# Tail of the message-passing kernel: FP8 view of the unpacked counts as matmul weights, reordered ACT and VectorE work, index loads moved to the sync queue

A Trainium2 kernel in Tile, reviewed for correctness before it was run.

## The reference

~~~python
import numpy as np
def setup_inputs():
    N, E, D = 512, 65536, 1024
    return {
        "features": np.random.randn(N, D).astype(np.float32),
        "src": np.random.randint(0, N, size=(E,)).astype(np.int64),
        "dst": np.random.randint(0, N, size=(E,)).astype(np.int64),
        "w": np.random.randn(D, D).astype(np.float32),
    }
def reference(features, src, dst, w):
    N, D = features.shape
    src_feat = features[src]
    msg = src_feat @ w
    out = np.zeros((N, D), dtype=np.float32)
    np.add.at(out, dst, msg)
    return out.astype(np.float32)
import numpy as _np_drawn
_drawn = setup_inputs
def setup_inputs():
    _np_drawn.random.seed(125018694)
    return _drawn()
~~~

## The kernel before

This version passed the check below.

~~~python
from contextlib import ExitStack
import concourse.bass as bass
import concourse.tile as tile
from concourse import bass_utils, mybir
from concourse._compat import with_exitstack
FP = mybir.dt.float32
FPH = mybir.dt.float16
BF = mybir.dt.bfloat16
I32 = mybir.dt.int32
U32 = mybir.dt.uint32
I16 = mybir.dt.int16
U8 = mybir.dt.uint8
F8 = mybir.dt.float8e5
ALU = mybir.AluOpType
ACTF = mybir.ActivationFunctionType
P = 128
N_NODES = 512
D = 1024
E = 65536
NCOLS = E // P
XCOLS = NCOLS + 2
CHUNKS = [40, 64, 112, 104, 88, 66, 40]
FIRST = 2
CMAX = max(CHUNKS)
LAST = 2
LANES = 8
WORD_BITS = (0x1F3 << 9) | 0x1DF
@with_exitstack
def kernel_body(
    ctx: ExitStack,
    tc: tile.TileContext,
    features: bass.AP,
    src: bass.AP,
    dst: bass.AP,
    w: bass.AP,
    out: bass.AP,
):
    nc = tc.nc
    N, Dm = features.shape
    E_ = src.shape[0]
    assert (N, Dm, E_) == (N_NODES, D, E), (N, Dm, E_)
    NS = N // P
    ND = Dm // P
    assert sum(CHUNKS) == XCOLS
    sb = ctx.enter_context(tc.tile_pool(name="mp_sb", bufs=1))
    psum = ctx.enter_context(tc.tile_pool(name="mp_psum", bufs=7, space=bass.MemoryType.PSUM))
    psum1 = ctx.enter_context(tc.tile_pool(name="mp_psum1", bufs=1, space=bass.MemoryType.PSUM))
    ring_ctx = tc.tile_pool(name="mp_ring", bufs=2)
    ring = ring_ctx.__enter__()
    ctx.enter_context(tc.manual_schedule())
    vec, act, pe, pool = nc.vector, nc.scalar, nc.tensor, nc.gpsimd
    src_raw = sb.tile([P, XCOLS, 2], I32, name="src_raw")
    dst_raw = sb.tile([P, XCOLS, 2], I32, name="dst_raw")
    src_v = src.rearrange("(p j) -> p j", p=P).bitcast(I32).rearrange("p (j t) -> p j t", t=2)
    dst_v = dst.rearrange("(p j) -> p j", p=P).bitcast(I32).rearrange("p (j t) -> p j t", t=2)
    starts = [sum(CHUNKS[:t]) for t in range(len(CHUNKS))]
    c0, ca = CHUNKS[0], starts[FIRST]
    nc.sync.dma_start(src_raw[:, 0:ca, :], src_v[:, 0:ca, :])
    act.dma_start(dst_raw[:, 0:ca, :], dst_v[:, 0:ca, :])
    ident = sb.tile([P, P], FPH, name="ident")
    blank = sb.tile([P, 512], FPH, name="blank")
    ones = sb.tile([P, CHUNKS[0]], I32, name="ones")
    top = sb.tile([P, 1], FP, name="top")
    vec.memset(blank[:], 0.0)
    vec.memset(ident[:], 1.0)
    vec.memset(ones[:], 1)
    vec.memset(top[:], 158.0 * 8388608.0)
    vec.memset(src_raw[:, NCOLS:XCOLS, :], -1)
    vec.memset(dst_raw[:, NCOLS:XCOLS, :], 0)
    f_sb = sb.tile([P, NS, D], FPH, name="f_sb")
    f_v = features.rearrange("(a i j) d -> i a j d", a=32, i=NS, j=4)
    pool.dma_start(f_sb[:, 0, :], f_v[0])
    pool.affine_select(ident[:], ident[:], pattern=[[-1, P]], compare_op=ALU.is_equal,
                       fill=0.0, base=0, channel_multiplier=1)
    for i in range(1, NS):
        pool.dma_start(f_sb[:, i, :], f_v[i])
    w_sb = sb.tile([P, ND, D], FPH, name="w_sb")
    w_v = w.rearrange("(m p) d -> p m d", p=P)
    pool.dma_start(w_sb[:, 0:4, 0:512], w_v[:, 0:4, 0:512])
    pool.dma_start(src_raw[:, ca:NCOLS, :], src_v[:, ca:, :])
    pool.dma_start(dst_raw[:, ca:NCOLS, :], dst_v[:, ca:, :])
    pool.dma_start(w_sb[:, 4:8, 0:512], w_v[:, 4:8, 0:512])
    pool.dma_start(w_sb[:, :, 512:D], w_v[:, :, 512:D])
    u_t = sb.tile([P, XCOLS], I32, name="u_t")
    sh_t = sb.tile([P, XCOLS], I32, name="sh_t")
    e_t = sb.tile([P, XCOLS], I32, name="e_t")
    v_t = sb.tile([P, XCOLS], I32, name="v_t")
    vs_t = sb.tile([P, XCOLS], I32, name="vs_t")
    vd_t = sb.tile([P, CHUNKS[0]], I32, name="vd_t")
    wi_t = sb.tile([P, XCOLS], I32, name="wi_t")
    dl_t = sb.tile([P, CHUNKS[0]], I32, name="dl_t")
    kx_t = sb.tile([P, XCOLS, 4], I32, name="kx_t")
    lx_t = sb.tile([P, CHUNKS[0], 4], I32, name="lx_t")
    dk_t = sb.tile([P, XCOLS], I32, name="dk_t")
    z_t = sb.tile([P, CMAX, 4], I32, name="z_t")
    far_t = sb.tile([P, CMAX, LANES], FP, name="far_t")
    bits_t = sb.tile([P, CMAX, LANES], I32, name="bits_t")
    pack_t = sb.tile([P, NCOLS], I32, name="pack_t")
    pair_t = sb.tile([P, NCOLS // 2], I32, name="pair_t")
    m_t = sb.tile([P, NCOLS // 2], I32, name="m_t")
    def codes(a, b):
        s, d = src_raw[:, a:b, 0], dst_raw[:, a:b, 0]
        vec.tensor_scalar(u_t[:, a:b], d, 1, 16, op0=ALU.logical_shift_right, op1=ALU.bitwise_and)
        vec.scalar_tensor_tensor(u_t[:, a:b], s, 12, u_t[:, a:b],
                                 op0=ALU.bitwise_and, op1=ALU.bitwise_or)
        act.activation(v_t[:, a:b], u_t[:, a:b], ACTF.Copy, bias=36.0, scale=3.0)
        vec.tensor_scalar(sh_t[:, a:b], s, 3, 3, op0=ALU.bitwise_and, op1=ALU.logical_shift_left)
        if a == 0:
            vec.tensor_scalar(e_t[:, 0:c0], d[:, 0:c0], 31, None, op0=ALU.bitwise_and)
            vec.tensor_scalar(e_t[:, c0:b], d[:, c0:b], 0x1DF, None, op0=ALU.bitwise_and)
        else:
            vec.tensor_scalar(e_t[:, a:b], d, 0x1DF, None, op0=ALU.bitwise_and)
    def values(a, b):
        if a == 0:
            vec.tensor_tensor(vd_t[:], ones[:], e_t[:, 0:c0], op=ALU.logical_shift_left)
        vec.tensor_tensor(vs_t[:, a:b], v_t[:, a:b], sh_t[:, a:b], op=ALU.logical_shift_left)
    def find_pairs(a, b):
        vec.scalar_tensor_tensor(pack_t[:, a:b], src_raw[:, a:b, 0], 9, dst_raw[:, a:b, 0],
                                 op0=ALU.logical_shift_left, op1=ALU.bitwise_or)
        act.activation(m_t[:, a // 2:b // 2], pack_t[:, a + 1:b:2], ACTF.Copy, bias=8388608.0)
        pr = pair_t[:, a // 2:b // 2]
        vec.tensor_tensor(pr, pack_t[:, a:b:2], pack_t[:, a + 1:b:2], op=ALU.bitwise_xor)
        vec.tensor_scalar(pr, pr, WORD_BITS, None, op0=ALU.bitwise_and)
    def part_pairs(a, b):
        odd = vs_t[:, a + 1:b:2]
        vec.scalar_tensor_tensor(odd, pair_t[:, a // 2:b // 2], 0, odd,
                                 op0=ALU.not_equal, op1=ALU.mult)
    def take_out():
        mf = sb.tile([P, 1], FP, name="mf")
        mi = mf.bitcast(I32)
        vec.scalar_tensor_tensor(m_t[:], pair_t[:], 0, m_t[:], op0=ALU.is_equal, op1=ALU.mult,
                                 accum_out=mf[:])
        vec.tensor_scalar(src_raw[:, NCOLS:NCOLS + 1, 0], mi[:], 9, 0x258000,
                          op0=ALU.logical_shift_right, op1=ALU.bitwise_xor)
        vec.tensor_scalar(dst_raw[:, NCOLS:NCOLS + 1, 0], mi[:], 511, None,
                          op0=ALU.bitwise_and)
    def lanes(to, key, x, k):
        act.activation(key, x, ACTF.Copy, bias=-(0.5 - 0.5 ** (k + 1)), scale=0.5 ** k)
        for l in range(0, LANES, 2):
            act.activation(to[:, :, l // 2], key, ACTF.Copy,
                           bias=-float(l + 65536 * (l + 1)), scale=65537.0)
    def s_lanes(a, b):
        lanes(kx_t[:, a:b], wi_t[:, a:b], src_raw[:, a:b, 0], 4)
    def d_lanes(a, b):
        lanes(lx_t[:, a:b], dl_t[:, a:b], dst_raw[:, a:b, 0], 6)
    def d_words(a, b):
        n = b - a
        act.activation(dk_t[:, a:b], e_t[:, a:b], ACTF.Copy, bias=-240.0)
        for l in range(0, LANES, 2):
            act.activation(z_t[:, :n, l // 2], dk_t[:, a:b], ACTF.Copy, scale=-65537.0,
                           bias=(64.0 * l + 31 - 240) * 65537 + 65536 * 65)
        act.activation(far_t[:, :n], z_t[:, :n].bitcast(I16), ACTF.Abs)
        act.activation(bits_t[:, :n], far_t[:, :n], ACTF.Relu, scale=-8388608.0, bias=top[:])
        xo = ring.tile([P, CMAX, LANES], I32, name="xo", tag="xo")
        act.activation(xo[:, :n].bitcast(U32), bits_t[:, :n].bitcast(FP), ACTF.Copy)
        return xo
    cpack_ps = psum1.tile([P, 256], FP, name="cpack_ps", padded_shape=[P, 512])
    def onehots(a, n, xo=None):
        b = a + n
        so = ring.tile([P, CMAX, 32], I32, name="so", tag="so")
        do = ring.tile([P, CMAX, 64], I32, name="do", tag="do")
        if xo is None:
            xo = ring.tile([P, CMAX, LANES], I32, name="xo", tag="xo")
            vec.scalar_tensor_tensor(
                xo[:, :n, :], lx_t[:, a:b].bitcast(I16), 0,
                vd_t[:, a:b].unsqueeze(2).broadcast_to([P, n, LANES]),
                op0=ALU.is_equal, op1=ALU.mult)
        kx = kx_t[:, a:b].bitcast(I16)
        vsb = vs_t[:, a:b].unsqueeze(2).broadcast_to([P, n, LANES])
        for p in range(32 // LANES):
            vec.scalar_tensor_tensor(
                so[:, :n, p * LANES:(p + 1) * LANES], kx, p * LANES, vsb,
                op0=ALU.is_equal, op1=ALU.mult)
        for k in range(8):
            o = do[:, :n, k * LANES:(k + 1) * LANES]
            if k <= 6:
                vec.tensor_scalar(o, xo[:, :n, :], 6 - k, 0x40404040,
                                  op0=ALU.logical_shift_left, op1=ALU.bitwise_and)
            else:
                vec.tensor_scalar(o, xo[:, :n, :], 1, 0x40404040,
                                  op0=ALU.logical_shift_right, op1=ALU.bitwise_and)
        return so, do
    def count(a, n, so, do):
        for c in range(0, n, 2):
            pe.matmul(
                cpack_ps[:],
                so[:, c:c + 2, :].bitcast(F8),
                do[:, c:c + 2, :].bitcast(F8),
                start=(a + c == 0),
                stop=(a + c == XCOLS - 2),
                perf_mode=mybir.MatmulPerfMode.DoubleRow,
                skip_group_check=True,
            )
    def idle(n):
        idle_ps = psum.tile([P, 512], FP, name="idle_ps", tag="ps")
        for _ in range(n):
            pe.matmul(idle_ps[:], blank[:, 0:P], blank[:], start=True, stop=True)
    ft_sb = sb.tile([P, ND, NS, P], FPH, name="ft_sb")
    fw_sb = sb.tile([P, NS, D], FPH, name="fw_sb")
    def transposes(i):
        t_ps = psum.tile([P, ND, P], FPH, name="t_ps", tag="ps")
        for m in range(ND):
            pe.transpose(t_ps[:, m, :], f_sb[:, i, m * P:(m + 1) * P], ident[:])
        act.copy(ft_sb[:, :, i, :], t_ps[:])
    p_ps = {}
    def project(h, i, m0=0, m1=ND):
        if m0 == 0:
            p_ps[h, i] = psum.tile([P, 512], FP, name="p_ps", tag="ps")
        for m in range(m0, m1):
            pe.matmul(p_ps[h, i][:], ft_sb[:, m, i, :], w_sb[:, m, h * 512:(h + 1) * 512],
                      start=(m == 0), stop=(m == ND - 1))
    def keep(h, i):
        act.copy(fw_sb[:, i, h * 512:(h + 1) * 512], p_ps[h, i][:])
    s_lanes(0, c0)
    d_lanes(0, c0)
    codes(0, ca)
    find_pairs(0, ca)
    values(0, ca)
    part_pairs(0, ca)
    s_lanes(c0, ca)
    spans = [(a, a + n) for a, n in zip(starts, CHUNKS)]
    xos = {1: d_words(*spans[1])}
    idle(15)
    transposes(0)
    idle(4)
    transposes(1)
    idle(4)
    transposes(2)
    so, do = onehots(0, c0)
    count(0, c0, so, do)
    transposes(3)
    so, do = onehots(c0, ca - c0, xos[1])
    s_lanes(*spans[2])
    find_pairs(ca, NCOLS)
    take_out()
    codes(ca, XCOLS)
    xos[2] = d_words(*spans[2])
    s_lanes(*spans[3])
    values(ca, XCOLS)
    part_pairs(ca, NCOLS)
    for i in range(NS):
        project(0, i, 0, 4)
    count(c0, ca - c0, so, do)
    for i in range(NS):
        project(0, i, 4, ND)
        keep(0, i)
    xos[3] = d_words(*spans[3])
    for i in range(NS - 1):
        if i == 2:
            s_lanes(*spans[4])
        project(1, i)
        keep(1, i)
    project(1, NS - 1, 0, LAST)
    s_lanes(spans[5][0], XCOLS)
    for t in range(FIRST, len(CHUNKS)):
        so, do = onehots(starts[t], CHUNKS[t], xos[t])
        if t + 2 < len(CHUNKS):
            xos[t + 2] = d_words(*spans[t + 2])
        count(starts[t], CHUNKS[t], so, do)
    project(1, NS - 1, LAST, ND)
    ring_ctx.__exit__(None, None, None)
    late = ctx.enter_context(tc.tile_pool(name="mp_late", bufs=1))
    cp_i = late.tile([P, 2, P], I32, name="cp_i")
    fld = late.tile([P, 4, NS, P], I32, name="fld")
    ct_sb = late.tile([P, 4, NS, P], FPH, name="ct_sb")
    accs = late.tile([P, 8], FP, name="accs")
    cp_v = cpack_ps.rearrange("p (b h lj) -> p h b lj", b=8, h=2)
    out_v = out.rearrange("(h l c r) d -> h c r l d", h=2, l=4, c=2)
    quarters = [(0, 0), (1, 0), (0, 1), (1, 1)]
    mx_i = late.tile([P, 1], I32, name="mx_i")
    s1 = late.tile([P, 1], FP, name="s1")
    one_f = late.tile([P, 1], FP, name="one_f")
    lost = late.tile([1, 1], I32, name="lost")
    junk = late.tile([P, NS * P], FPH, name="junk")
    o_ps = {}
    def convert(lh):
        vec.tensor_scalar(cp_i[:, lh].rearrange("p (b lj) -> p b lj", b=8), cp_v[:, lh],
                          32.0, None, op0=ALU.mult)
    def fields(q):
        jd, lh = quarters[q]
        for i in range(NS):
            vec.tensor_scalar(fld[:, q, i, :].rearrange("p (j b l) -> p j b l", j=4, b=8),
                              cp_i[:, lh].rearrange("p (b l j) -> p j b l", b=8, l=4),
                              3 * (i + 4 * jd), 7,
                              op0=ALU.logical_shift_right, op1=ALU.bitwise_and)
    def cast(q):
        act.activation(ct_sb[:, q], fld[:, q], ACTF.Copy, accum_out=accs[:, q:q + 1])
    def product(q, a, b):
        o_ps[q, a] = psum.tile([P, b - a], FP, name="o_ps", tag="ps", padded_shape=[P, 512])
        for i in range(NS):
            pe.matmul(o_ps[q, a][:], ct_sb[:, q, i, :], fw_sb[:, i, a:b],
                      start=(i == 0), stop=(i == NS - 1))
    def deliver(eng, q, a, b, queue=nc.sync):
        jd, lh = quarters[q]
        o = late.tile([P, b - a], FP, name=f"o{q}_{a}")
        (act.copy if eng is act else vec.tensor_copy)(o[:], o_ps[q, a][:])
        queue.dma_start(out_v[lh, jd][:, :, a:b], o[:])
    vec.memset(one_f[:], 1.0)
    convert(0)
    fields(0)
    for i in range(NS):
        act.copy(ct_sb[:, 0, i, :], fld[:, 0, i, :])
    keep(1, NS - 1)
    product(0, 0, 512)
    product(0, 512, D)
    fields(1)
    cast(1)
    act.activation(junk[:], ct_sb[:, 0], ACTF.Copy, accum_out=accs[:, 0:1])
    product(1, 0, 512)
    product(1, 512, D)
    deliver(vec, 0, 0, 512)
    deliver(act, 0, 512, D)
    convert(1)
    fields(2)
    cast(2)
    product(2, 0, 512)
    product(2, 512, D)
    deliver(vec, 1, 0, 512)
    deliver(act, 1, 512, D)
    fields(3)
    cast(3)
    vec.tensor_reduce(mx_i[:], cp_i[:], axis=mybir.AxisListType.XY, op=ALU.max)
    vec.tensor_scalar(accs[:, 4:5], mx_i[:], float(1 << 24), -4194304.0,
                      op0=ALU.is_ge, op1=ALU.mult)
    deliver(vec, 2, 0, 512)
    vec.tensor_reduce(s1[:], accs[:, 0:5], axis=mybir.AxisListType.X, op=ALU.add)
    product(3, 0, 512)
    product(3, 512, 768)
    product(3, 768, D)
    deliver(act, 2, 512, D)
    deliver(vec, 3, 0, 512)
    deliver(act, 3, 512, 768, act)
    deliver(vec, 3, 768, D)
    sum_ps = psum.tile([1, 1], FP, name="sum_ps", tag="ps", padded_shape=[P, 512])
    pe.matmul(sum_ps[:], s1[:], one_f[:], start=True, stop=True)
    vec.tensor_scalar(lost[:], sum_ps[:], float(E), None, op0=ALU.not_equal)
    flag = nc.values_load(lost[0:1, 0:1], min_val=0, max_val=1)
    with tc.If(flag > 0):
        general_path(tc, psum, features, w, out, src_raw, dst_raw)
def general_path(tc, psum, features, w, out, src_raw, dst_raw):
    nc = tc.nc
    vec, pe = nc.vector, nc.tensor
    NS, ND = N_NODES // P, D // P
    with tc.tile_pool(name="gp_sb", bufs=1) as gp:
        f32 = gp.tile([P, NS, D], FP, name="gp_f")
        nc.gpsimd.dma_start(f32[:], features.rearrange("(i p) d -> p i d", p=P))
        w32 = gp.tile([P, ND, D], FP, name="gp_w")
        nc.gpsimd.dma_start(w32[:], w.rearrange("(m p) d -> p m d", p=P))
        iota = gp.tile([P, N_NODES], FP, name="gp_iota")
        row = gp.tile([P, 1], FP, name="gp_row")
        vec.memset(iota[:], 1.0)
        vec.memset(row[:], -1.0)
        vec.tensor_tensor_scan(iota[:], iota[:], iota[:], row[:], op0=ALU.mult, op1=ALU.add)
        ks = gp.tile([P, NCOLS], FP, name="gp_ks")
        kd = gp.tile([P, NCOLS], FP, name="gp_kd")
        vec.tensor_copy(ks[:], src_raw[:, 0:NCOLS, 0])
        vec.tensor_copy(kd[:], dst_raw[:, 0:NCOLS, 0])
        zero = gp.tile([P, N_NODES], BF, name="gp_zero")
        vec.memset(zero[:], 0.0)
        c_ps = [psum.tile([P, N_NODES], FP, name=f"gp_c{i}", tag="ps") for i in range(NS)]
        for i in range(NS):
            pe.matmul(c_ps[i][:], zero[:, 0:P], zero[:], start=True, stop=False,
                      skip_group_check=True)
        so = gp.tile([P, N_NODES], BF, name="gp_so")
        do = gp.tile([P, N_NODES], BF, name="gp_do")
        with tc.For_i(0, NCOLS, 1) as c:
            vec.tensor_scalar(so[:], iota[:], ks[:, bass.ds(c, 1)], None, op0=ALU.is_equal)
            vec.tensor_scalar(do[:], iota[:], kd[:, bass.ds(c, 1)], None, op0=ALU.is_equal)
            for i in range(NS):
                pe.matmul(c_ps[i][:], so[:, i * P:(i + 1) * P], do[:], start=False, stop=False,
                          skip_group_check=True)
        for i in range(NS):
            pe.matmul(c_ps[i][:], zero[:, 0:P], zero[:], start=False, stop=True,
                      skip_group_check=True)
        c32 = gp.tile([P, NS, N_NODES], FP, name="gp_c32")
        for i in range(NS):
            vec.tensor_copy(c32[:, i, :], c_ps[i][:])
        at32 = gp.tile([P, ND * N_NODES], FP, name="gp_at")
        with tc.For_i(0, ND, 1) as m:
            a_ps = psum.tile([P, N_NODES], FP, name="gp_aps", tag="ps")
            fm = gp.tile([P, NS, P], FP, name="gp_fm")
            vec.tensor_copy(fm[:], f32[:, :, bass.ds(m * P, P)])
            for i in range(NS):
                pe.matmul(a_ps[:], fm[:, i, :], c32[:, i, :],
                          start=(i == 0), stop=(i == NS - 1))
            vec.tensor_copy(at32[:, bass.ds(m * N_NODES, N_NODES)], a_ps[:])
        at_v = at32.rearrange("p (m n) -> p m n", m=ND)
        with tc.For_i(0, N_NODES, P) as r:
            ar = gp.tile([P, ND, P], FP, name="gp_ar")
            vec.tensor_copy(ar[:], at_v[:, :, bass.ds(r, P)])
            for h in range(2):
                o_ps = psum.tile([P, 512], FP, name="gp_ops", tag="ps")
                for m in range(ND):
                    pe.matmul(o_ps[:], ar[:, m, :],
                              w32[:, m, h * 512:(h + 1) * 512],
                              start=(m == 0), stop=(m == ND - 1))
                o_sb = gp.tile([P, 512], FP, name="gp_o")
                vec.tensor_copy(o_sb[:], o_ps[:])
                nc.gpsimd.dma_start(out[bass.ds(r, P), h * 512:(h + 1) * 512], o_sb[:])
_INS = ['features', 'src', 'dst', 'w']
_OUTS = [((512, 1024), 'float32')]
def kernel(**inputs):
    import numpy as _np
    import concourse.bacc as _bacc
    import concourse.tile as _tile
    from concourse import mybir as _mybir
    from concourse.bass_utils import run_bass_kernel_spmd as _run
    nc = _bacc.Bacc("TRN2", target_bir_lowering=False, num_devices=1)
    arrays, args = {}, []
    for name in _INS:
        a = _np.ascontiguousarray(inputs[name])
        if a.dtype.kind in "iu":
            a = a.astype(_np.int64)
        arrays[f"in_{name}_dram"] = a
        args.append(nc.dram_tensor(f"in_{name}_dram", a.shape, _mybir.dt.from_np(a.dtype), kind="ExternalInput").ap())
    for i, (shape, dtype) in enumerate(_OUTS):
        dt = _mybir.dt.from_np(_np.dtype(dtype))
        args.append(nc.dram_tensor(f"out_{i}_dram", shape, dt, kind="ExternalOutput").ap())
    with _tile.TileContext(nc) as tc:
        kernel_body(tc, *args)
    r = _run(nc, [arrays], core_ids=[0])
    got = tuple(r.results[0][f"out_{i}_dram"] for i in range(len(_OUTS)))
    return got[0]
~~~

## The change

The change removes the fp16 cast of the unpacked edge counts. Each count is 0 to 7, so the low byte of its int32 field, read as float8e5, equals the count times 2^-16; TensorE takes it directly with a step of four bytes, and the evacuation multiplies by 65536. ScalarE then only sums the fields for the overflow test, and that work moves off the critical path. The later index columns are loaded early on the sync queue, and half of the last projection is now left until after the counting matmuls.

~~~diff
--- before.py
+++ after.py
@@ -21,9 +21,9 @@
 XCOLS = NCOLS + 2
 CHUNKS = [40, 64, 112, 104, 88, 66, 40]
 FIRST = 2
 CMAX = max(CHUNKS)
-LAST = 2
+LAST = 4
 LANES = 8
 WORD_BITS = (0x1F3 << 9) | 0x1DF
 @with_exitstack
 def kernel_body(
@@ -56,16 +56,20 @@
     starts = [sum(CHUNKS[:t]) for t in range(len(CHUNKS))]
     c0, ca = CHUNKS[0], starts[FIRST]
     nc.sync.dma_start(src_raw[:, 0:ca, :], src_v[:, 0:ca, :])
     act.dma_start(dst_raw[:, 0:ca, :], dst_v[:, 0:ca, :])
+    nc.sync.dma_start(src_raw[:, ca:NCOLS, :], src_v[:, ca:, :])
+    nc.sync.dma_start(dst_raw[:, ca:NCOLS, :], dst_v[:, ca:, :])
     ident = sb.tile([P, P], FPH, name="ident")
     blank = sb.tile([P, 512], FPH, name="blank")
     ones = sb.tile([P, CHUNKS[0]], I32, name="ones")
     top = sb.tile([P, 1], FP, name="top")
+    one_f = sb.tile([P, 1], FP, name="one_f")
     vec.memset(blank[:], 0.0)
     vec.memset(ident[:], 1.0)
     vec.memset(ones[:], 1)
     vec.memset(top[:], 158.0 * 8388608.0)
+    vec.memset(one_f[:], 1.0)
     vec.memset(src_raw[:, NCOLS:XCOLS, :], -1)
     vec.memset(dst_raw[:, NCOLS:XCOLS, :], 0)
     f_sb = sb.tile([P, NS, D], FPH, name="f_sb")
     f_v = features.rearrange("(a i j) d -> i a j d", a=32, i=NS, j=4)
@@ -76,10 +80,8 @@
         pool.dma_start(f_sb[:, i, :], f_v[i])
     w_sb = sb.tile([P, ND, D], FPH, name="w_sb")
     w_v = w.rearrange("(m p) d -> p m d", p=P)
     pool.dma_start(w_sb[:, 0:4, 0:512], w_v[:, 0:4, 0:512])
-    pool.dma_start(src_raw[:, ca:NCOLS, :], src_v[:, ca:, :])
-    pool.dma_start(dst_raw[:, ca:NCOLS, :], dst_v[:, ca:, :])
     pool.dma_start(w_sb[:, 4:8, 0:512], w_v[:, 4:8, 0:512])
     pool.dma_start(w_sb[:, :, 512:D], w_v[:, :, 512:D])
     u_t = sb.tile([P, XCOLS], I32, name="u_t")
     sh_t = sb.tile([P, XCOLS], I32, name="sh_t")
@@ -261,16 +263,14 @@
     ring_ctx.__exit__(None, None, None)
     late = ctx.enter_context(tc.tile_pool(name="mp_late", bufs=1))
     cp_i = late.tile([P, 2, P], I32, name="cp_i")
     fld = late.tile([P, 4, NS, P], I32, name="fld")
-    ct_sb = late.tile([P, 4, NS, P], FPH, name="ct_sb")
     accs = late.tile([P, 8], FP, name="accs")
     cp_v = cpack_ps.rearrange("p (b h lj) -> p h b lj", b=8, h=2)
     out_v = out.rearrange("(h l c r) d -> h c r l d", h=2, l=4, c=2)
     quarters = [(0, 0), (1, 0), (0, 1), (1, 1)]
     mx_i = late.tile([P, 1], I32, name="mx_i")
     s1 = late.tile([P, 1], FP, name="s1")
-    one_f = late.tile([P, 1], FP, name="one_f")
     lost = late.tile([1, 1], I32, name="lost")
     junk = late.tile([P, NS * P], FPH, name="junk")
     o_ps = {}
     def convert(lh):
@@ -282,56 +282,56 @@
             vec.tensor_scalar(fld[:, q, i, :].rearrange("p (j b l) -> p j b l", j=4, b=8),
                               cp_i[:, lh].rearrange("p (b l j) -> p j b l", b=8, l=4),
                               3 * (i + 4 * jd), 7,
                               op0=ALU.logical_shift_right, op1=ALU.bitwise_and)
-    def cast(q):
-        act.activation(ct_sb[:, q], fld[:, q], ACTF.Copy, accum_out=accs[:, q:q + 1])
+    def add_up(q):
+        act.activation(junk[:], fld[:, q], ACTF.Copy, accum_out=accs[:, q:q + 1])
     def product(q, a, b):
         o_ps[q, a] = psum.tile([P, b - a], FP, name="o_ps", tag="ps", padded_shape=[P, 512])
         for i in range(NS):
-            pe.matmul(o_ps[q, a][:], ct_sb[:, q, i, :], fw_sb[:, i, a:b],
+            pe.matmul(o_ps[q, a][:], fld[:, q, i, :].bitcast(F8)[:, 0:4 * P:4], fw_sb[:, i, a:b],
                       start=(i == 0), stop=(i == NS - 1))
     def deliver(eng, q, a, b, queue=nc.sync):
         jd, lh = quarters[q]
         o = late.tile([P, b - a], FP, name=f"o{q}_{a}")
-        (act.copy if eng is act else vec.tensor_copy)(o[:], o_ps[q, a][:])
+        if eng is act:
+            act.activation(o[:], o_ps[q, a][:], ACTF.Copy, scale=65536.0)
+        else:
+            vec.tensor_scalar(o[:], o_ps[q, a][:], 65536.0, None, op0=ALU.mult)
         queue.dma_start(out_v[lh, jd][:, :, a:b], o[:])
-    vec.memset(one_f[:], 1.0)
     convert(0)
     fields(0)
-    for i in range(NS):
-        act.copy(ct_sb[:, 0, i, :], fld[:, 0, i, :])
-    keep(1, NS - 1)
     product(0, 0, 512)
     product(0, 512, D)
     fields(1)
-    cast(1)
-    act.activation(junk[:], ct_sb[:, 0], ACTF.Copy, accum_out=accs[:, 0:1])
+    keep(1, NS - 1)
+    add_up(0)
     product(1, 0, 512)
     product(1, 512, D)
     deliver(vec, 0, 0, 512)
     deliver(act, 0, 512, D)
     convert(1)
     fields(2)
-    cast(2)
+    add_up(1)
     product(2, 0, 512)
     product(2, 512, D)
-    deliver(vec, 1, 0, 512)
-    deliver(act, 1, 512, D)
+    deliver(act, 1, 0, 512)
+    deliver(vec, 1, 512, D)
     fields(3)
-    cast(3)
+    add_up(2)
     vec.tensor_reduce(mx_i[:], cp_i[:], axis=mybir.AxisListType.XY, op=ALU.max)
     vec.tensor_scalar(accs[:, 4:5], mx_i[:], float(1 << 24), -4194304.0,
                       op0=ALU.is_ge, op1=ALU.mult)
-    deliver(vec, 2, 0, 512)
-    vec.tensor_reduce(s1[:], accs[:, 0:5], axis=mybir.AxisListType.X, op=ALU.add)
     product(3, 0, 512)
     product(3, 512, 768)
     product(3, 768, D)
-    deliver(act, 2, 512, D)
+    deliver(act, 2, 0, 512)
+    deliver(vec, 2, 512, D)
+    add_up(3)
     deliver(vec, 3, 0, 512)
     deliver(act, 3, 512, 768, act)
     deliver(vec, 3, 768, D)
+    vec.tensor_reduce(s1[:], accs[:, 0:5], axis=mybir.AxisListType.X, op=ALU.add)
     sum_ps = psum.tile([1, 1], FP, name="sum_ps", tag="ps", padded_shape=[P, 512])
     pe.matmul(sum_ps[:], s1[:], one_f[:], start=True, stop=True)
     vec.tensor_scalar(lost[:], sum_ps[:], float(E), None, op0=ALU.not_equal)
     flag = nc.values_load(lost[0:1, 0:1], min_val=0, max_val=1)
~~~

## The check

The check is the build for the chip, then a run in the instruction-level simulator with its race detector on. The run must end, and the outputs must be finite and agree with the reference within bounds. The ways it can end:

A. it passes
B. a data race: two accesses to the same memory (SBUF, PSUM or DRAM) that nothing orders, a PSUM bank conflict among them
C. a semaphore race: a wait that different increments can meet, or an increment or clear that is not ordered with a wait and can change what the wait sees
D. deadlock or hang: instructions wait on each other for ever, whether the build finds the cycle, the simulator stops, or the run times out
E. NaN or inf turns up in an output or on the way
F. wrong values: finite, but they differ from the reference by more than the check allows
G. a read of memory that was never written or still holds another tile's data, or an access out of bounds
H. the build refuses the kernel: no space, an operand or instruction that the hardware rules do not allow, or a check of the builder such as low-precision accumulation
I. the chip stops the program with an error

## The review, before the run

**fw_sb, the second half of node block 3.** This place deserves the least trust.

The first loop of the second half runs `for i in range(NS - 1)`, so it keeps only i = 0, 1, 2. The only writer of `fw_sb[:, 3, 512:1024]` is `keep(1, NS - 1)`. Its source is the accumulator finished by `project(1, NS - 1, LAST, ND)`.

Before the change, that keep stood ahead of both quarter-0 products. Now the order is `convert(0)`, `fields(0)`, `product(0, 0, 512)`, `product(0, 512, D)`, `fields(1)`, `keep(1, NS - 1)`.

`product(0, 512, D)` loops i = 0..3 over `fw_sb[:, i, a:b]`. At i = 3 it reads exactly the 512 columns that nothing has written yet.

Tile takes dependencies from the order of the code. The read finds no earlier writer of those bytes, so no wait is made. The later keep becomes a write after a read and waits for that matmul. `manual_schedule()` also keeps the written order on each engine, so nothing brings the keep forward.

`fw_sb` is in the bufs=1 pool `mp_sb`, opened first, so no earlier tile occupied those bytes. They still hold the simulator's NaN fill. A zero weight does not help, since 0 × NaN is NaN. All of `o_ps[0, 512]` turns NaN: 128 rows by 512 columns. `deliver(act, 0, 512, D)` would then send it to `out`.

The fallback does not repair this. `lost` comes from the sums of `fld`, which do not depend on `fw_sb`.

`product(0, 0, 512)` is safe, because `keep(0, i)` ran for all four i. Products for q = 1, 2 and 3 come after the keep in the code, and those that read its columns are ordered by it.

**Race on the same bytes.** PE reads and ACT writes later, with Tile's wait between them. This is an ordered access in the wrong direction, so the race detector has nothing to report.

**FP8 view.** In e5m2, codes 0–3 are subnormals n·2^-16. Codes 4–7 are 2^-14·(1 + (n−4)/4), which is also n·2^-16. The map is exact, and `scale=65536.0` undoes it in fp32. The slice `[:, 0:4 * P:4]` of 512 bytes gives 128 columns, and the low byte comes first. A step of four elements lies well within the weight-step range on the Trainium skill's TensorE page. FP8 weights beside fp16 moving data carry a small risk of refusal by the builder.

**PSUM slots.** The pool has seven, plus one bank for `cpack_ps`. After the counts, the live tiles are `p_ps[1,3]` and the two q0 products, then the two q1 products: five. q0 is delivered before the q2 products and q1 before the q3 products, so no slot wait closes a cycle. The delayed keep waits only on an earlier PE instruction.

**LAST = 4.** `project(1, 3, 0, 4)` starts the group and m = 4..7 finish it in the same bank. Counting uses a different bank. Safe.

**Index loads.** The sync DMAs write columns ca..511. The memsets write 512..513, so they are disjoint. `find_pairs(ca, NCOLS)` waits through Tile. Safe.

**accs and junk.** Columns 0–3 are written by `add_up`, and column 4 by VectorE. The reduction into `s1` now follows `add_up(3)`. `junk` is rewritten four times, by ACT only, and never read. Flattened output against a [P, 4, 128] input was already used by the version that passed. Safe.

**one_f.** It moved to `sb` and is set early. Safe. The `late` pool shrinks, so space is not a worry.

**E or G.** The root is a read of never-written bytes, which is G by its cause. `fw_sb` as a tile has been written elsewhere, so a check for a tile with no writer would not catch it. The NaN fill is what makes it visible, at the matmul or its output, so E is the more likely report.

Chances: A 3%, B 2%, C 1%, D 1%, E 52%, F 2%, G 35%, H 3%, I 1%.

Forecast: E

## The result

The version read memory that it had not written, or went out of bounds.

~~~text
RuntimeError: Attempt to read data for sbuf tensor fw_sb_116 (id: 33) accessed memory that's uninitialized
~~~

## The repair

A later version passed the same check. Against the failing version:

~~~diff
--- before.py
+++ after.py
@@ -300,10 +300,10 @@
         queue.dma_start(out_v[lh, jd][:, :, a:b], o[:])
     convert(0)
     fields(0)
+    keep(1, NS - 1)
     product(0, 0, 512)
     product(0, 512, D)
     fields(1)
-    keep(1, NS - 1)
     add_up(0)
     product(1, 0, 512)
     product(1, 512, D)
~~~

## Which parts matter

Each of these was run through the same check:

- only the part of the repair at lines 303 to 303 (from `product(0, 0, 512)`) of the failing version: passed the check
- only the part of the repair at lines 306 to 306 (from `keep(1, NS - 1)`) of the failing version: read memory that it had not written, or went out of bounds, as before

## Why

**The fault.** The change moves `keep(1, NS - 1)` below the quarter-0 products. The failing order is:

- `convert(0)`
- `fields(0)`
- `product(0, 0, 512)`
- `product(0, 512, D)`
- `fields(1)`
- `keep(1, NS - 1)`

`fw_sb` is written only by `keep(h, i)`, which fills `fw_sb[:, i, h * 512:(h + 1) * 512]`. That makes eight pieces. `keep(0, i)` runs for i = 0..3. The loop `for i in range(NS - 1)` runs `keep(1, i)` for i = 0, 1 and 2. The eighth piece, `fw_sb[:, 3, 512:1024]`, is written only by `keep(1, NS - 1)`.

`product(0, 0, 512)` reads columns 0 to 511 for i = 0..3, and all four pieces are written by then. `product(0, 512, D)` reads `fw_sb[:, i, a:b]` with a = 512 and b = 1024. Its trips i = 0, 1 and 2 read written pieces. Its trip i = 3 reads the eighth piece, whose writer comes later in the code.

Tile derives its waits from the accesses that come before an instruction in the code. This read has no earlier writer, so no wait is made for it. The later keep is then ordered as a write after the read, which is the wrong direction. The simulator refuses the read: `Attempt to read data for sbuf tensor fw_sb_116 (id: 33) accessed memory that's uninitialized`.

The accumulator itself is complete in time. `project(1, NS - 1, LAST, ND)` stands before the late pool is opened. Only its copy to SBUF comes too late.

**The repair.** The repair adds `keep(1, NS - 1)` ahead of `product(0, 0, 512)` and removes the one after `fields(1)`.

- The added line alone passed the check. Both keeps are then present. The second copies the same finished accumulator into the same bytes again.
- The removal alone failed as before. No line then writes the eighth piece at all.

So the added line is the cure and the removal only drops a redundant copy. It is a real cure and does not merely silence the check: the matmul now has an earlier writer to wait for, and it reads the projection it needs. By the code, placing the keep between the two quarter-0 products would also do, since the first does not read the piece (not run).

**What has nothing to do with it.** The repaired version keeps the float8e5 view of `fld`, the scale of 65536 on evacuation, `LAST = 4`, the index loads on the sync queue, the moved `one_f`, and `add_up` with its order. All of these passed unchanged. `LAST = 4` defers less of the last projection than before, and the projection still finishes before the products.

**Not settled.** The message names the tensor but neither the instruction nor the byte range. That it is trip i = 3 of `product(0, 512, D)` follows from counting writers and readers. For the run with only the removal, no message text is printed beyond the class of failure.

## On a chip

By the code it would do harm on a chip: the last matmul of `product(0, 512, D)` would take whatever bytes that part of SBUF held, so 128 output rows by 512 columns could be wrong. The `lost` flag does not depend on `fw_sb`, so the fallback would not be taken because of it. This rests on the code alone, and no chip run is shown.

## The review in hindsight

The review named the cause but chose another letter. It found the tensor, the exact piece, the reading matmul and the late writer. The deciding step was counting the writers: "The only writer of `fw_sb[:, 3, 512:1024]` is `keep(1, NS - 1)`", set against the i = 3 trip of `product(0, 512, D)`.

The step that went wrong was "`fw_sb` as a tile has been written elsewhere, so a check for a tile with no writer would not catch it." It assumed, without checking, that a check for unwritten memory works on whole tiles. The tool refused the read although seven of the eight pieces of `fw_sb` had writers earlier in the code.

The review had already written that the root is "a read of never-written bytes, which is G by its cause". In the code the read of the moving operand comes before any NaN can reach `o_ps` or `out`, so asking what fails first favoured G.

The doubt about FP8 weights beside fp16 moving data proved unfounded for this check, since the repaired version keeps them.

## What to carry to other kernels

When a copy out of PSUM is moved later in a Tile kernel, list every piece of the destination with its writer, and find the first reader of each piece in code order. A loop that stops one short, such as `range(NS - 1)`, leaves a last piece whose single writer is easy to move past its reader. Tile orders a read after writers that stand earlier in the code; a writer placed later only becomes a write after that read. The simulator can refuse a read of unwritten bytes even when most of the tensor has been written.
